# A change to a kernel

A Trainium2 kernel in raw Bass. Each change is traced through the code before it is run; then its result is given, and at the end why.

## The inputs

From the reference program:

~~~python
D_MODEL = 1024
BATCH = 1
SEQ = 512
DEPTH = 2
DEC_BATCH = 1
DEC_SEQ = 2048
PAST_LEN = 128
H_A = 6
HEAD_A = 64
A_W = H_A * HEAD_A
LORA_W = 64
LORA_A = 64
DECAY_SCALE = math.exp(-0.5)
H_B = 6
D_NOPE = 64
D_ROPE = 32
D_QK = D_NOPE + D_ROPE
D_V = 64
B_W = H_B * D_V
Q_RANK = 192
KV_RANK = 128
ROPE_THETA = 10000.0
Q_BLOCK = 128
C_GROUPS = 4
C_W = 256
C_GW = C_W // C_GROUPS
CHUNK = 128
D_MIX = A_W + B_W + C_W
CONV_W = 3
A_CONV_COLS = 3 * A_W + 2 * LORA_W + 2 * LORA_A
IN_COLS = A_CONV_COLS + A_W + Q_RANK + KV_RANK + D_ROPE + B_W + 3 * C_W
NORM_EPS = 1e-6
GN_EPS = 64e-5
kernel_name = "hybrid_rwkv7_mla_gmlp_encoder"
_drawn_inputs = setup_inputs
def setup_inputs(seed: int = 0) -> dict:
    key = jax.random.key(seed)
    ks = jax.random.split(key, 32)
    n = lambda i, shape: jax.random.normal(ks[i], shape, jnp.float32)
    D = D_MODEL
    conv_base = jnp.array([0.25, 1.0, 0.25], jnp.float32)[None, :, None]
    return {
        'x_prompt': n(0, (BATCH, SEQ, D)),
        'x_sample': n(1, (DEC_BATCH, DEC_SEQ, D)),
        'c_prompt': n(2, (BATCH, D)),
        'c_sample': n(3, (DEC_BATCH, D)),
        'norm_w': 1.0 + 0.02 * n(4, (DEPTH, D)),
        'ada_w': n(5, (DEPTH, D, 3 * D)) * (0.5 * D ** -0.5),
        'ada_b': 0.1 * n(6, (DEPTH, 3 * D)),
        'w_in': n(7, (DEPTH, D, IN_COLS)) * D ** -0.5,
        'conv_a': conv_base + 0.1 * n(8, (DEPTH, CONV_W, A_CONV_COLS)),
        'decay_w0': 0.5 * n(9, (DEPTH, 2, A_W)),
        'decay_up': n(10, (DEPTH, 2, LORA_W, A_W)) * (0.5 * LORA_W ** -0.5),
        'iclr_a0': 0.5 * n(11, (DEPTH, 2, A_W)),
        'iclr_up': n(12, (DEPTH, 2, LORA_A, A_W)) * (0.5 * LORA_A ** -0.5),
        'k_k': 0.85 + 0.05 * n(13, (DEPTH, A_W)),
        'k_a': 1.0 + 0.05 * n(14, (DEPTH, A_W)),
        'r_k': 0.1 * n(15, (DEPTH, H_A, HEAD_A)),
        'gn_w': 1.0 + 0.02 * n(16, (DEPTH, A_W)),
        'gn_b': 0.02 * n(17, (DEPTH, A_W)),
        'q_norm_w': 1.0 + 0.02 * n(18, (DEPTH, Q_RANK)),
        'w_uq': n(19, (DEPTH, Q_RANK, H_B * D_QK)) * Q_RANK ** -0.5,
        'kv_norm_w': 1.0 + 0.02 * n(20, (DEPTH, KV_RANK)),
        'w_ukv': n(21, (DEPTH, KV_RANK, H_B * (D_NOPE + D_V))) * KV_RANK ** -0.5,
        'qk_q_norm_w': 1.0 + 0.02 * n(22, (DEPTH, D_QK)),
        'qk_k_norm_w': 1.0 + 0.02 * n(23, (DEPTH, D_QK)),
        'sgu_ln_w': 1.0 + 0.02 * n(24, (DEPTH, C_W)),
        'sgu_ln_b': 0.02 * n(25, (DEPTH, C_W)),
        'w_s': n(26, (DEPTH, C_GROUPS, CHUNK, CHUNK)) * (0.5 * CHUNK ** -0.5),
        'b_s': 1.0 + 0.1 * n(27, (DEPTH, C_GROUPS, CHUNK)),
        'w_out': n(28, (DEPTH, D_MIX, D)) * D_MIX ** -0.5,
    }
def setup_inputs(seed=0):
    import zlib
    import numpy as np
    out = dict(_drawn_inputs(seed))
    spreads = {}
    factors = {'norm_w': 3.784,
     'decay_up': 3.206,
     'k_k': 200.0,
     'k_a': 3.819,
     'gn_w': 187.608,
     'gn_b': 190.743,
     'q_norm_w': 26.461,
     'w_uq': 3.477,
     'kv_norm_w': 29.683,
     'qk_q_norm_w': 29.965,
     'qk_k_norm_w': 27.729,
     'sgu_ln_w': 52.528,
     'sgu_ln_b': 48.112,
     'b_s': 12.842}
    for name, (base, spread) in spreads.items():
        noise = np.random.default_rng([zlib.crc32(name.encode()), seed]).standard_normal(out[name].shape)
        drawn = base * np.exp(spread * noise) if base else spread * noise
        out[name] = __import__('jax').numpy.asarray(drawn.astype(out[name].dtype))
    for name, factor in factors.items():
        out[name] = (out[name] * factor).astype(out[name].dtype)
    return out
~~~

## The kernel

This version passes the check below. Parts that the changes do not touch are left out, as marked.

~~~python
import itertools
import math
from contextlib import ExitStack, contextmanager
import numpy as np
import concourse.bass as bass
from concourse import mybir
F32 = mybir.dt.float32
ALU = mybir.AluOpType
ACT = mybir.ActivationFunctionType
AX = mybir.AxisListType
P = 128
D = 1024
KD = D // P
T0, T1 = 512, 2048
T = T0 + T1
# ... lines 16 to 18 left out
NT = T // P
LAYERS = 2
# ... lines 21 to 23 left out
NCONV = 11
NFB = NCONV + BA
WF = NFB * P
DECAY = math.exp(-0.5)
HB, DQK, DN, DR, DV = 6, 96, 64, 32, 64
QR, KVR = 192, 128
CW, CG, CGW = 256, 4, 64
Z_CQ, Z_CKV, Z_KR, Z_GB, Z_U, Z_V, Z_GC, WT = 0, 192, 320, 352, 736, 992, 1248, 1504
# ... lines 32 to 38 stand in the diff
def slot_of(kind, parity):
    return ((3, 2, 0, 1), (0, 1, 3, 2))[parity % 2][kind]
class Uses:
    def __init__(self, banks=8, base=0):
        self.order, self.at, self.n, self.banks, self.base = [], {}, {"act": 0, "dve": 0}, banks, base
    def add(self, label, engine):
        self.n[engine] += 1
        self.at[label] = len(self.order)
        self.order.append((engine, self.n[engine]))
# ... lines 48 to 67 left out
def stage(nc, names):
    ctx = ExitStack()
    sems = [ctx.enter_context(nc.semaphore(f"{n}_{next(STAGES)}")) for n in names.split()]
# ... lines 71 to 82 left out
    def wait(self, n=None):
        self.eng.wait_ge(self.sem, self.n if n is None else n)
def build(nc, d):
    ctx = ExitStack()
    with ctx:
        def sb(name, shape, c=ctx):
            return c.enter_context(nc.sbuf_tensor(name, shape, F32))
        ps = ctx.enter_context(nc.psum_tensor("ps", [P, 8, 512], F32))
# ... lines 91 to 95 left out
        ident = kc[:, K_ID:K_ID + P]
        sems = [dict(nc=nc, d=d, ps=ps, kc=kc, col=cols[l], amod=amod, eps=eps, ident=ident) for l in range(LAYERS)]
        wt_in = ctx.enter_context(nc.semaphore("wt_in"))
        wtb_in = ctx.enter_context(nc.semaphore("wtb_in"))
        late_in = ctx.enter_context(nc.semaphore("late_in"))
        rows0_in = ctx.enter_context(nc.semaphore("rows0_in"))
        blocks0_in = ctx.enter_context(nc.semaphore("blocks0_in"))
        h0_in = ctx.enter_context(nc.semaphore("h0_in"))
        z0_in = ctx.enter_context(nc.semaphore("z0_in"))
        g_sent = [ctx.enter_context(nc.semaphore(f"gate_piece_sent{n}")) for n in range(2)]
        piece_sent = [ctx.enter_context(nc.semaphore(f"piece_sent{n}")) for n in range(3)]
        tile0_in = ctx.enter_context(nc.semaphore("tile0_in"))
        last_head_sent = ctx.enter_context(nc.semaphore("last_head_sent"))
        last_group_sent = ctx.enter_context(nc.semaphore("last_group_sent"))
        first_in = ctx.enter_context(nc.semaphore("first_heads_in"))
        last_keys_sent = ctx.enter_context(nc.semaphore("last_keys_sent"))
        for l in range(LAYERS):
            later = ExitStack()
            with ExitStack() as tail:
# ... lines 115 to 119 left out
                src0 = tail.enter_context(nc.sbuf_tensor(f"src0_{l}", [P, TPG * D], F32))
                xc0 = tail.enter_context(nc.sbuf_tensor(f"xc0_{l}", [P, 2 * G], F32))
                step0 = (src0[:, 0:2 * BA * 10 * CH].rearrange("p (e m k t) -> p e m k t", e=2, m=BA, t=CH),
                         xc0[:, 0:4 * HA * SUB].rearrange("p (k s c) -> p k s c", k=2, s=2))
                with ExitStack() as tokens:
                    wt_a = tokens.enter_context(nc.sbuf_tensor(f"w_tokens{l}", [P, KD, G], F32))
                    wf_a = tokens.enter_context(nc.sbuf_tensor(f"w_both{l}", [P, KD, 2 * G], F32))
                    hT0 = tokens.enter_context(nc.sbuf_tensor(f"hT0_{l}", [P, KD, P], F32))
                    with nc.sbuf_tensor(f"w_features{l}", [P, KD, WF - 2 * G], F32) as wf_b:
                        feature_projection(l, wf_a, wf_b, wt_a, wt_in, wtb_in, hT0, h0_in, go, g_sent, st, src0, xc0, cols, sg, **sems[l])
                    token_projection(l, wt_a, wf_a, wt_in, wtb_in, hT0, h0_in, g_sent, go[1], st, piece_sent, zb, rope, z0_in, src0, xc0, step0, rows0_in, blocks0_in, **sems[l])
# ... lines 131 to 137 stand in the diff
                late = [weights.enter_context(nc.sbuf_tensor(f"{n}{l}", shape, F32))
                        for n, shape in (("w_out", [P, KD, D]), ("w_gating", [P, CG, P]), ("ln", [P, 2, CW]))]
                qk = weights.enter_context(nc.sbuf_tensor(f"qk{l}", [P, 2 * T], F32))
                oa0 = weights.enter_context(nc.sbuf_tensor(f"oa0{l}", [P, 2, HA * DH], F32))
                odd_out = weights.enter_context(nc.sbuf_tensor(f"odd_out{l}", [P, NT, DV], F32))
# ... lines 143 to 145 left out
                mla_attention(l, late, late_in, qk, odd_out, tile0, tile0_in, last_head_sent, last_group_sent, first, first_in, last_keys_sent, **sems[l])
                first_heads.close()
# ... lines 148 to 165 left out
def modulation_columns(v, ps, col, amod, summed):
    made = ps[:, BANK_M:BANK_M + 2, 0:16].rearrange("p c (b m s) -> p b s c m", b=2, s=2)
    column = lambda at: col[:, at:at + KD].rearrange("p (c m) -> p c m", c=2).unsqueeze(1).to_broadcast([P, 2, 2, 4])
    scale, shift = (amod[:, :, n, :].rearrange("p s (c m) -> p s c m", c=2) for n in range(2))
    v.tensor_tensor(scale, made[:, 1, :, :, :], column(C_ADAB + KD), ALU.add).then_inc(summed, 1)
    v.wait_ge(summed, 1)
    v.scalar_tensor_tensor(scale, scale, 1.0, column(C_NORM), ALU.add, ALU.mult).then_inc(summed, 1)
    v.tensor_tensor(shift, made[:, 0, :, :, :], column(C_ADAB), ALU.add).then_inc(summed, 1)
def feature_projection(l, wf_a, wf_b, wt_a, wt_in, wtb_in, hT0, h0_in, go, g_sent, st, src0, xc0, cols, sg, nc, d, ps, kc, col, amod, eps, ident):
# ... lines 175 to 188 left out
    with ExitStack() as ctx:
        def sb(name, shape):
            return ctx.enter_context(nc.sbuf_tensor(f"feat{l}_" + name, shape, F32))
# ... lines 192 to 207 left out
        with stage(nc, "x_in zeroed square_sums roots normed turned_in modulated copied c11 combined products sums t_made edges centre tapped conv kept0 kept1 o0 o1 o2 o3 first0 first1 first2 first3 "
# ... lines 209 to 211 left out
            kept, o_sent = (kept0, kept1), (o0, o1, o2, o3)
            pieces_sent = lambda n, count: 16 * (l * len(range(n, BA * NG, 2)) + count)
            first, rows_of = (first0, first1, first2, first3), d["x"] if l == 0 else d["xs"]
            part, wf_in = (part0, part1, part2, part3, part4, part5), (wf0, wf1, wf2, wf3, wf4)
# ... lines 216 to 239 left out
            def _(sp):
# ... lines 241 to 247 left out
                def store_conv(g, m):
                    n = NCONV * g + m
                    sp.wait_ge(conv, n + 1)
                    sp.dma_start(d["zf"][m * P:(m + 1) * P, g * G + 1:g * G + 1 + width(g)], co[n % NO][:, 0:width(g)]).then_inc(o_sent[n % NO], 16)
# ... lines 252 to 258 left out
                if l == 0:
                    for n in range(KD):
                        if n >= NA:
                            sp.wait_ge(used, n - NA + 1)
                        sp.dma_start(ada[n % NA], d["ada_w"][:, n, 0:2 * D]).then_inc(part[n % NA], 16)
# ... lines 264 to 268 left out
                for g in range(NG):
# ... lines 270 to 276 left out
                    for m in range(NCONV):
# ... lines 278 to 280 left out
                        if g == NG - 1 and m == 2 * FREED + 1:
                            sp.wait_ge(products, made_by_pe(NPAIR * g + FREED, p4))
# ... lines 283 to 297 left out
                for i in range(NO):
                    sp.wait_ge(o_sent[i], 16 * len(range(i, NCONV * NG, NO)))
            @block.gpsimd
            def _(p):
                def root(g):
# ... lines 303 to 305 left out
                    p.tensor_scalar(ss[:, 1, :], ss[:, 0, :], 1.0 / D, 1e-6, ALU.mult, ALU.add).then_inc(roots, 1)
                    p.wait_ge(roots, 2 * g + 1)
                    p.tensor_tensor(ss[:, 2, :], ss[:, 1, :], eps[:, 0:1].to_broadcast([P, TPG]), ALU.pow).then_inc(roots, 1)
                def weight_sums(n):
# ... lines 310 to 316 left out
                    if n >= 2:
                        p.wait_ge(products, made_by_pe(n - 2, p3))
# ... lines 319 to 350 left out
            def _(a):
                def square(g, j):
                    if g:
                        a.wait_ge(x_in, 16 * g)
                        a.wait_ge(roots, 2 * g)
# ... lines 356 to 360 left out
                def middle(g, m):
                    n = NCONV * g + m
                    a.wait_ge(edges, n + 1)
                    if n >= NO:
                        a.wait_ge(o_sent[n % NO], 16 * (n // NO))
                    a.activation(co[n % NO][:, 0:width(g)], z[n % NS][:, 1:1 + width(g)], ACT.Copy,
                                 scale=col[:, C_CONV + NCONV + m:C_CONV + NCONV + m + 1]).then_inc(centre, 1)
# ... lines 368 to 380 left out
                if l == 0:
                    a.wait_ge(made, 1)
                    for b in range(2):
                        a.activation(mrows[64:66, 512 * b:512 * (b + 1)], ps[64:66, BANK_M + b, :], ACT.Copy).then_inc(rows_s, 1)
                for n in range(NG * NPAIR + 1):
                    g, i = divmod(n, NPAIR)
                    if n < NG * NPAIR:
                        a.wait_ge(products, made_by_pe(n, p1))
                        if n >= 2:
                            a.wait_ge(combined, made_by_dve(n - 2, v_21))
                        a.activation(u[n % 2][:, :], ps[:, BANK_A, 0:HN], ACT.Copy).then_inc(copied, 1)
# ... lines 392 to 396 left out
                    if n < NG * NPAIR:
                        a.wait_ge(products, made_by_pe(n, p2))
                        output_free(a, g, 2 * i)
                        a.activation(output(g, 2 * i)[:, 0:HN], ps[:, BANK_A, 0:HN], ACT.Copy).then_inc(c11, 1)
# ... lines 401 to 404 left out
            def _(v):
                def normalise(g):
                    v.wait_ge(roots, 2 * g + 2)
                    for j in range(TPG):
                        v.tensor_scalar(x[:, j, :], x[:, j, :], ss[:, 2, j:j + 1], None, ALU.mult).then_inc(normed, 1)
                def modulate(g, k):
                    v.wait_ge(turned_in, KD * g + k + 1)
                    if g >= 2 and k == 0:
                        v.wait_ge(products, made_by_pe(NPAIR * (g - 1) - 1, p4))
# ... lines 414 to 416 left out
                def token_sums(g, which):
                    quarter = lambda r, c: hT[g % 2][:, HK * r:HK * (r + 1), HN * c:HN * (c + 1)]
                    v.wait_ge(modulated, KD * (g + 1))
                    for q in which:
                        if g:
                            v.wait_ge(products, made_by_pe(NPAIR * g - 1, (p5, p6, p7, p4)[q]))
# ... lines 423 to 581 left out
def token_projection(l, wt_a, wt_b, wt_in, wtb_in, hT0, h0_in, gate_piece_sent, go1, st, piece_sent, zb, rope, z0_in, src0, xc0, step0, rows0_in, blocks0_in, nc, d, ps, kc, col, amod, eps, ident):
# ... lines 583 to 595 left out
        for pair in range(2):
# ... lines 597 to 616 left out
    with ExitStack() as ctx:
        def sb(name, shape):
            return ctx.enter_context(nc.sbuf_tensor(f"prep{l}_" + name, shape, F32))
# ... lines 620 to 640 left out
        with stage(nc, "up h_in0 h_in1 h_in2 rk_in0 rk_in1 val_in low_in ga_in z_filled z_out "
# ... lines 642 to 772 left out
            def _(a):
# ... lines 774 to 784 left out
                def powers(g, e):
                    a.wait_ge(decayed, 2 * g + e + 1)
                    at = 1 if e == 0 else 0
                    a.activation(pw[:, :, :, at:at + CH], ip[:, :, :].rearrange("p m (c t) -> p m c t", t=CH), ACT.Exp, scale=-DECAY).then_inc(inverse, 1)
                    a.activation(ip[:, :, :], ip[:, :, :], ACT.Exp, scale=DECAY).then_inc(inverse, 1)
                def blocks_out(g, e):
                    if g:
                        a.wait_ge(l_sent, 16 * 2 * TPG * g)
                    for pair in range(2):
                        u = ("L", g, e, pair, 1)
                        a.wait_ge(filled, uses.ready(u))
                        b0 = uses.bank(("L", g, e, pair, 0))
# ... lines 797 to 801 left out
                        last.then_inc(act_out, 2)
                def turn(g):
                    a.wait_ge(solved, g + 1)
                    a.activation(M[:, :, :].rearrange("p c (h i) -> p c h i", h=2), Z[:, :, :].rearrange("p i (h c) -> p c h i", h=2), ACT.Copy).then_inc(turned, 1)
                def blend(g, e):
                    a.wait_ge(mixed, 2 * g + e + 1)
                    for m in range(BA):
                        a.activation(aa[:, m, :], aa[:, m, :], ACT.Identity, scale=col[:, C_KA + m:C_KA + m + 1], bias=km[:, m:m + 1]).then_inc(blended, 1)
                a.wait_ge(ready, 1)
                for g in range(NG):
# ... lines 812 to 815 left out
                    for b in range(BA):
                        a.activation(kk[:, b, :], rk_in[g % 2][:, BA + b, :], ACT.Copy, scale=col[:, C_KK + b:C_KK + b + 1]).then_inc(keys, 1)
# ... lines 818 to 825 left out
                    a.activation(norm[:, :], ps[0:NR, uses.bank(("norm", g, 0)), :], ACT.Sqrt).then_inc(act_out, 2)
# ... lines 827 to 864 left out
            def _(pe):
# ... lines 866 to 882 left out
                def bank_free(u):
                    f = uses.former(u)
                    if f:
                        pe.wait_ge(act_out if f[0] == "act" else dve_out, f[1])
# ... lines 887 to 891 left out
                def blocks(g, e):
                    pe.wait_ge(scaled_out, 2 * g + e + 1)
                    for pair in range(2):
                        bank_free(("L", g, e, pair, 0))
                        bank_free(("L", g, e, pair, 1))
                        b0 = uses.bank(("L", g, e, pair, 0))
                        for j in range(2):
                            for m in range(BA):
                                for p in range(2):
                                    t0 = (2 * pair + j) * P + CH * p
# ... lines 902 to 955 left out
            def _(v):
# ... lines 957 to 964 left out
                def decay_sums(g, e):
                    one = 0 if e == 0 else CH
                    v.wait_ge(act_out, uses.emptied(("w", g, e, BA - 1))[1])
# ... lines 968 to 976 left out
                def direction(g, e):
# ... lines 978 to 980 left out
                    v.wait_ge(act_out, uses.emptied(("a", g, e, BA - 1))[1])
# ... lines 982 to 984 left out
                    if n:
                        eb, gb = (n - 1) % 2, (n - 1) // 2
                        v.wait_ge(dir_sent[eb], 16 * 2 * (gb + 1))
                        v.wait_ge(filled, uses.ready(("L", gb, eb, 1, 1)))
# ... lines 989 to 1027 left out
                v.tensor_scalar(km[:, :], col[:, C_KA:C_KA + BA], -1.0, 1.0, ALU.mult, ALU.add).then_inc(ready, 1)
                for m in range(BA):
                    v.tensor_scalar(rkb[:, m, :], kc[:, K_BD:K_BD + P], col[:, C_RK + m:C_RK + m + 1], None, ALU.mult).then_inc(ready, 1)
                v.wait_ge(ready, 1 + BA)
                for g in range(NG):
# ... lines 1033 to 1036 left out
                    v.wait_ge(act_out, uses.emptied(("norm", g, 1))[1])
# ... lines 1038 to 1072 left out
def scan_blocks(sp, d, q, xc, arrived):
    for s in range(2):
        for p in range(2):
            e = p ^ s
            t0 = scan_tile(q, e) * P + CH * p
            for kind in range(2):
                rows = ((kind * 2 + e) * NG + t0 // G) * BA * (G // SUB)
                blocks = d["xi"][rows:rows + BA * (G // SUB), :].rearrange("(q n) (i c) -> (n i) q c", q=BA, i=SUB)
                sp.dma_start(xc[slice(CH * p, CH * p + CH), kind, s, :].rearrange("p (q c) -> p q c", q=BA), blocks[t0 % G:t0 % G + CH, :, :]).then_inc(arrived, 16)
def rwkv_scan(l, piece_sent, zb, rope, z0_in, step0, rows0_in, blocks0_in, first, qT, first_in, last_keys_sent, nc, d, ps, kc, col, amod, eps, ident):
# ... lines 1083 to 1087 left out
    def tile(q, e):
        return q if e == 0 else NT - 1 - q
# ... lines 1090 to 1098 left out
    def step(q):
        nxt = q + 1
        more = nxt < NT
        T = [[("T", nxt, m)] if more else [] for m in range(BA)]
        A = [[("A", nxt, m)] if more else [] for m in range(BA)]
# ... lines 1104 to 1109 left out
    last_q = NT - 1
    order = [("T", 0, m) for m in range(BA)] + [("A", 0, m) for m in range(BA)] + [("C", 0)]
    order += solve(0) + [("QKV", 0, 0)] + applied(0) + [("QKV", 0, 1)]
    for q in range(NT):
        order += step(q)
    order += [("QK", last_q, 0), ("QK", last_q, 1)]
    by_act = ("T", "Y", "XT", "KV", "U0", "W1", "R", "C", "QKV", "QK")
# ... lines 1117 to 1128 stand in the diff
                user[b] = [order[n - 1], u]
            continue
        at[u] = number[u]
        if u[0] in singles:
            banks = [min(range(8), key=lambda b: used_at[b])]
# ... lines 1134 to 1139 left out
    with ExitStack() as ctx:
        def sb(name, shape):
            return ctx.enter_context(nc.sbuf_tensor(f"scan{l}_" + name, shape, F32))
# ... lines 1143 to 1159 left out
        tw = sb("tw", [P, 2, 2, HB, DR])
# ... lines 1161 to 1163 left out
        qks = [sb(f"qk{n}", [P, NH2, DQK]) for n in range(2)]
        sn = sb("sn", [P, 2, NH2])
        va = sb("va", [P, HB, DV + 1])
        work = sb("work", [P, NH2 * DQK])
        sq = work[:, :].rearrange("p (h f) -> p h f", f=DQK)
        rt = work[:, 0:2 * NH2 * DR].rearrange("p (n h f) -> p n h f", n=2, h=NH2)
# ... lines 1170 to 1178 stand in the diff
            emptied = {"act": act_out, "dve": dve_out}
            def wait_z(eng, q):
                if q == 0:
                    eng.wait_ge(z0_in, 32 * (l + 1))
                else:
                    eng.wait_ge(z_in[q % 2], 32 * (q // 2 + q % 2))
            def wait_for(eng, *label):
                name, n = emptied_by[label]
                eng.wait_ge(emptied[name], n)
            def wait_pe(eng, *label):
                eng.wait_ge(filled, at[label] + 1)
            @block.sync
            def _(sp):
# ... lines 1192 to 1195 left out
                def load_z(q):
                    if q == NT - 1:
                        for n in range(3):
                            sp.wait_ge(piece_sent[n], 16 * (l + 1) * NT)
                    rows = slice(q * P, (q + 1) * P)
                    sp.dma_start(zb[:, q % 2, :], d["zt"][rows, 0:Z_GB]).then_inc(z_in[q % 2], 16)
# ... lines 1202 to 1208 stand in the diff
                def store_out(q):
                    wait_for(sp, "O", q)
                    for s in range(2):
                        for p in range(2):
                            e = p ^ s
                            row = e * T + tile(q, e) * P + CH * p
                            sp.dma_start(d["oa"][row:row + CH, :], out[q % 2][HALF[1 - p], s, :]).then_inc(o_sent[q % 2], 16)
# ... lines 1216 to 1218 left out
                for side in range(2):
                    w0 = R_QKW + side * DQK + DN
                    sp.dma_start(wr[:, 0, side, :], d["rows"][l:l + 1, w0:w0 + DR].to_broadcast([P, DR])).then_inc(loaded, 16)
# ... lines 1222 to 1224 left out
                for q in range(NT):
                    if q and q + 1 < NT:
                        sp.wait_ge(rotated, q)
                        load_z(q + 1)
                    if q + 2 < NT:
# ... lines 1230 to 1233 left out
                        sp.wait_ge(spread, 3 * q + 3)
                        load_rows(q + 2)
                        load_blocks(q + 2)
                    store_values(q)
# ... lines 1238 to 1244 stand in the diff
                sp.wait_ge(o_sent0, 64 * (NT // 2))
                sp.wait_ge(o_sent1, 64 * (NT // 2))
                sp.wait_ge(va_sent, 16 * NT)
            @block.gpsimd
            def _(p):
# ... lines 1250 to 1270 left out
                def weighted_tables(q):
                    wait_z(p, q)
                    if q:
                        p.wait_ge(rotated, q)
# ... lines 1275 to 1277 left out
                    last.then_inc(tables, 1)
                def latent_roots(q):
                    p.wait_ge(c_sums, q + 1)
                    p.tensor_scalar(ss[:, 1, q % 2, :], ss[:, 0, q % 2, :], 1e-6, None, ALU.add).then_inc(c_roots, 1)
                    p.wait_ge(c_roots, 2 * q + 1)
                    p.tensor_tensor(ss[:, 0, q % 2, :], ss[:, 1, q % 2, :], eps[:, 0:2], ALU.pow).then_inc(c_roots, 1)
                def head_roots(q):
                    p.wait_ge(summed, q + 1)
                    p.tensor_scalar(sn[:, 1, :], sn[:, 0, :], 1e-6, None, ALU.add).then_inc(roots, 1)
                    p.wait_ge(roots, 2 * q + 1)
                    p.tensor_tensor(sn[:, 0, :], sn[:, 1, :], eps[:, 0:1].to_broadcast([P, NH2]), ALU.pow).then_inc(roots, 1)
# ... lines 1289 to 1295 left out
                p.tensor_scalar(signed[:, :, 0, :], turned[:, :, 1, :], -1.0, None, ALU.mult).then_inc(weighted, 1)
                p.tensor_copy(signed[:, :, 1, :], turned[:, :, 0, :]).then_inc(weighted, 1)
                p.wait_ge(weighted, 2)
# ... lines 1299 to 1306 left out
            def _(a):
                def head_squares(q):
                    a.wait_ge(rope_keys, q + 1)
                    wait_for(a, "QKV", q, 1)
                    if q:
                        a.wait_ge(rotated, q)
                    a.activation(sq, qks[q % 2][:, :, :], ACT.Square, scale=DQK ** -0.5).then_inc(squared, 1)
                def c_squares(q):
                    wait_z(a, q)
                    if q:
                        a.wait_ge(c_sums, q)
                    a.activation(csq[:, 0:QR], zb[:, q % 2, 0:QR], ACT.Square, scale=QR ** -0.5, accum_out=ss[:, 0, q % 2, 0:1])
                    a.activation(csq[:, QR:], zb[:, q % 2, QR:QR + KVR], ACT.Square, scale=KVR ** -0.5,
                                 accum_out=ss[:, 0, q % 2, 1:2]).then_inc(c_sums, 1)
                a.wait_ge(zeroed, 3)
                c_squares(0)
                for u in order:
# ... lines 1324 to 1329 stand in the diff
                        (m,) = rest
                        if q >= 2:
                            wait_pe(a, "O", q - 2)
                        a.activation(tok[q % 2][:, :, m, :, :].rearrange("p e k t -> p e (k t)"), pair(u, 512), ACT.Copy).then_inc(act_out, 1)
                    elif name == "Y":
                        a.activation(Y[:, :, :].rearrange("p h i -> p (h i)"), b1[:, 0:HA * SUB], ACT.Copy).then_inc(act_out, 1)
                    elif name == "XT":
                        for s in range(2):
                            for p in range(2):
                                into, _, cols_ = off_block(s, p)
                                last = a.activation(XT[q % 2][into, s, :, cols_], b1[into, 0:HA * SUB].rearrange("p (h c) -> p h c", c=SUB), ACT.Copy, scale=-1.0)
                        last.then_inc(act_out, 1)
                    elif name == "KV":
                        if q >= 2:
                            wait_pe(a, "U0", q - 2)
                        a.activation(kv[q % 2][:, :, :, :].rearrange("p s h i -> p s (h i)"), pair(u, HA * CH), ACT.Copy).then_inc(act_out, 1)
                    elif name == "U0":
                        if q:
                            wait_for(a, "U", q - 1, 1)
                        a.activation(u0[:, :, :, :].rearrange("p s h i -> p s (h i)"), pair(u, HA * CH), ACT.Copy, scale=-1.0).then_inc(act_out, 1)
                    elif name == "W1":
                        a.activation(src[q % 3][:, :, :, 1:9:7, :].rearrange("p e m c i -> p c (e m) i"), pair(u, HA * CH).rearrange("p c (n i) -> p c n i", i=CH), ACT.Copy, scale=-1.0).then_inc(act_out, 1)
                    elif name == "R":
# ... lines 1353 to 1359 left out
                        last.then_inc(act_out, 1)
# ... lines 1361 to 1364 left out
                    elif name == "C":
# ... lines 1366 to 1369 left out
                        a.activation(cT[:, 0, :], b1[:, 0:P], ACT.Copy, scale=col[:, C_QN:C_QN + 1])
                        a.activation(cT[0:QR - P, 1, :], b1[0:QR - P, P:2 * P], ACT.Copy, scale=col[0:QR - P, C_QN + 1:C_QN + 2])
                        a.activation(cT[:, 2, :], b1[:, 2 * P:3 * P], ACT.Copy, scale=col[:, C_KVN:C_KVN + 1]).then_inc(act_out, 1)
                    elif name == "QKV":
                        (n,) = rest
                        a.wait_ge(c_roots, 2 * q + 2)
                        rq, rkv = ss[:, 0, q % 2, 0:1], ss[:, 0, q % 2, 1:2]
# ... lines 1377 to 1383 stand in the diff
                                a.wait_ge(va_sent, 16 * q)
# ... lines 1385 to 1396 stand in the diff
                v.memset(S[0][:, :, :, :], 0.0).then_inc(zeroed, 1)
                v.memset(cT[:, :, :], 0.0).then_inc(zeroed, 1)
                v.memset(va[:, :, :], 1.0).then_inc(zeroed, 1)
# ... lines 1400 to 1406 stand in the diff
                    v.tensor_reduce(sn[:, 0, :], sq, AX.X, ALU.add).then_inc(summed, 1)
                def scale_heads(q):
                    v.wait_ge(roots, 2 * q + 2)
                    qk = qks[q % 2]
                    ch.link(v.tensor_tensor(qk[:, :, :], qk[:, :, :], sn[:, 0, :].unsqueeze(2).to_broadcast([P, NH2, DQK]), ALU.mult))
                def rotate(q):
                    part = qks[q % 2][:, :, DN:DQK]
                    turned = part.rearrange("p h (x f) -> p h x f", x=2)[:, :, ::-1, :]
                    v.wait_ge(tables, q + 1)
                    ch.wait()
                    sides = lambda n: tw[:, n, :, :, :].rearrange("p s h f -> p (s h) f")
                    v.tensor_tensor(rt[:, 0, :, :], part, sides(0), ALU.mult)
                    ch.link(v.tensor_tensor(rt[:, 1, :, :].rearrange("p h (x f) -> p h x f", x=2), turned,
# ... lines 1420 to 1425 stand in the diff
                        continue
                    if name == "R":
                        (s,) = rest
                        if q:
                            wait_for(v, "O", q - 1)
# ... lines 1431 to 1434 left out
                        continue
# ... lines 1436 to 1472 left out
                    elif name == "O":
                        if q >= 2:
                            v.wait_ge(o_sent[q % 2], 64 * (q // 2))
                        wait_for(v, "R", q, 0)
                        wait_for(v, "R", q, 1)
# ... lines 1478 to 1482 left out
                    if u == ("U", last_q, 1):
                        head_sums(last_q)
                    if name == "A" and q and rest == [2]:
                        head_sums(q - 1)
                    if name == "O":
                        if q < last_q:
# ... lines 1489 to 1494 stand in the diff
            def _(pe):
# ... lines 1496 to 1502 stand in the diff
                    b0 = bank_of[u]
                    b = ps[:, b0, :]
                    x, t, mt = src[q % 3], tok[q % 2], mats[q % 2]
                    if name == "T":
                        (m,) = rest
# ... lines 1508 to 1588 left out
                    elif name == "C":
# ... lines 1590 to 1592 left out
                        last = pe.transpose(b[:, 2 * P:3 * P], zb[:, q % 2, QR:QR + KVR], ident)
                    elif name == "QKV":
                        (n,) = rest
                        wait_for(pe, "C", q)
                        pe.wait_ge(loaded, 64)
                        for k in range(2):
                            b = ps[:, b0 + k, :]
                            if n == 0:
                                w = slice(k * 3 * DQK, (k + 1) * 3 * DQK)
                                pe.matmul(b[:, 0:3 * DQK], cT[:, 0, :], wuq[:, 0, w], start=True, stop=False)
# ... lines 1603 to 1613 stand in the diff
    NSLOT = 1 + T1 // P
    GROUPS = 1 + T1 // G
    KB0, KB1 = T0 // P, T1 // P
    NPART = P // SUB
    slots = [(h, s) for h in range(HB) for s in range(NSLOT)]
# ... lines 1619 to 1654 left out
    with ExitStack() as ctx:
        def sb(name, shape):
            return ctx.enter_context(nc.sbuf_tensor(f"att{l}_" + name, shape, F32))
# ... lines 1658 to 1677 left out
        with stage(nc, "in0 in1 second_in v_in0 v_in1 scored maxed masked max_folded negated exps flipped summed o_out folded inverted normed sent0 sent1 zeroed fold_in chain") as (
# ... lines 1679 to 1681 left out
            def _(sp):
                def load_queries(h, c0, c1, sem):
                    sp.dma_start(heads_in[h % 2][0:DQK, Q0 + c0:Q0 + c1], d["qkt"][h * DQK:(h + 1) * DQK, c0:c1]).then_inc(sem, 16)
                def load_keys(h, c0, c1, sem):
                    sp.dma_start(heads_in[h % 2][0:DQK, K0 + c0:K0 + c1], d["qkt"][(HB + h) * DQK:(HB + h + 1) * DQK, c0:c1]).then_inc(sem, 16)
                def load_v(h):
                    for c in range(NPART):
                        r = slice(SUB * c, SUB * (c + 1))
                        for n0, n1, t0, keys in ((0, KB0, 0, T0 // NPART), (KB0, NT, T0, T1 // NPART)):
                            rows = d["va"][t0 + keys * c:t0 + keys * (c + 1), h * (DV + 1):h * (DV + 1) + DV]
                            sp.dma_start(Vs[h % 2][r, n0:n1, :], rows.rearrange("(n p) c -> p n c", p=SUB)).then_inc(v_in[h % 2], 16)
                def load_tile0():
                    oa0, z0, x0, gn, bn, gate = tile0
                    for e in range(2):
                        sp.dma_start(oa0[:, e, :], d["oa"][e * T:e * T + P, :]).then_inc(tile0_in, 16)
                    sp.dma_start(z0, d["zt"][0:P, Z_GB:WT]).then_inc(tile0_in, 16)
                    sp.dma_start(x0, (d["x"] if l == 0 else d["xs"])[0:P, :]).then_inc(tile0_in, 16)
                    sp.dma_start(gn, d["gn"][:, 0:G].rearrange("(m p) t -> p m t", p=P)).then_inc(tile0_in, 16)
                    sp.dma_start(bn, d["bn"][:, 0:G].rearrange("(m p) t -> p m t", p=P)).then_inc(tile0_in, 16)
# ... lines 1701 to 1707 stand in the diff
                load_queries(1, 0, T, arrived[1])
                load_keys(1, 0, T, arrived[1])
                load_v(1)
                wo, ws, ln = late
                sp.dma_start(ws[:, :, :], d["w_s"][l * P:(l + 1) * P, :].rearrange("p (g n) -> p g n", g=CG)).then_inc(late_in, 16)
# ... lines 1713 to 1719 left out
                for h in range(HB):
                    if h + 2 < HB:
# ... lines 1722 to 1724 left out
                        sp.wait_ge(summed, GROUPS * (h + 1))
# ... lines 1726 to 1729 left out
                    for k in range(GROUPS):
                        if h == HB - 1 and k == GROUPS - 2:
                            sp.wait_ge(scored, 2 * NSLOT * HB)
# ... lines 1733 to 1736 left out
                sp.wait_ge(sent0, 16 * STORES * ((HB + 1) // 2))
                sp.wait_ge(sent1, 16 * STORES * (HB // 2 - 1))
            @block.tensor
            def _(pe):
# ... lines 1741 to 1775 left out
                def weigh(g, i):
                    h, k = divmod(g, GROUPS)
                    if i == 0:
                        if k == 0:
                            pe.wait_ge(v_in[h % 2], 16 * 2 * NPART * (h // 2 + 1))
                        pe.wait_ge(flipped, last_chunk[g] + 1)
# ... lines 1782 to 1791 left out
                    if final_pair((g, i)):
                        last.then_inc(summed, 1)
# ... lines 1794 to 1818 left out
            def _(a):
                def exponentials(m):
                    h, s = slots[m // 2]
                    k, n, b0 = group_of(m) % GROUPS, units_of(m), banks_of(m)
                    if m >= 4:
                        a.wait_ge(flipped, m - 3)
# ... lines 1825 to 1832 left out
                for m in range(2, len(due) + 2):
                    for g in summed_in(m - 1):
                        a.wait_ge(summed, g + 1)
                        if g >= 2:
                            a.wait_ge(normed, g - 1)
                        a.activation(oT[:, g % 2, :], ps[:, BANK_O, 0:QH], ACT.Copy).then_inc(o_out, 1)
# ... lines 1839 to 1841 left out
            def _(v):
# ... lines 1843 to 1846 left out
                def maxima(m):
                    n, b0 = units_of(m), banks_of(m)
                    v.wait_ge(scored, m + 1)
                    v.tensor_reduce(mx[:, m % 2, 0:n], ps[:, b0:b0 + 2, :].rearrange("p b (u k) -> p (b u) k", u=n // 2), AX.X, ALU.max).then_inc(maxed, 1)
# ... lines 1851 to 1859 left out
                def flip(m):
                    h, s = slots[m // 2]
                    g, n = group_of(m), units_of(m)
                    before = buffer_user_before(g)
                    if before is not None:
                        v.wait_ge(summed, before + 1)
                    v.wait_ge(exps, m + 1)
                    c0 = 2 * P * (m % 2) if s == 0 else P * ((s - 1) % TPG) + 2 * SUB * (m % 2)
                    into = turned_to(g)[:, :, c0:c0 + SUB * n].rearrange("p k (u q) -> p u k q", q=SUB)
                    v.transpose(into, pr[:, m % 4, :].rearrange("p (u k q) -> p u k q", u=n, q=SUB)).then_inc(flipped, 1)
# ... lines 1870 to 1892 left out
def out_projection(l, late, late_in, tile0, tile0_in, last_head_sent, last_group_sent, odd_out, cols, sg, nc, d, ps, kc, col, amod, eps, ident):
# ... lines 1894 to 1898 left out
    order = []
# ... lines 1900 to 1909 left out
    with ExitStack() as ctx:
        def sb(name, shape):
            return ctx.enter_context(nc.sbuf_tensor(f"fin{l}_" + name, shape, F32))
# ... lines 1913 to 1927 left out
        with stage(nc, "in0 in1 in2 in3 rest0 rest1 rest2 rest3 gates silu yb_s filled act_out dve_out stats rsv lnd yc_s cent squared vars rsn ya_s added chain sent0 sent1 sent2 sent3 "
# ... lines 1929 to 1932 left out
            arrived, rest, sent = (in0, in1, in2, in3), (rest0, rest1, rest2, rest3), (sent0, sent1, sent2, sent3)
# ... lines 1934 to 1946 left out
            def _(sp):
                def load_own(n):
# ... lines 1949 to 1953 left out
                    sp.dma_start(x[b][:, :], residual_of[rows, :]).then_inc(rest[b], 16)
                def load_heads(n):
                    sp.dma_start(ob[n % TPG][:, :], d["ob"][n * P:(n + 1) * P, :]).then_inc(rest[n % TPG], 16)
# ... lines 1957 to 1984 left out
            def _(a):
                def turned_out(u):
                    name, n = u
                    b0, nb = (3, 3) if name == "yb" else (6, 2)
                    a.wait_ge(filled, uses.ready(u))
                    a.activation(yT[n % TPG][:, b0:b0 + nb, :].rearrange("p b t -> p (b t)"), ps[:, uses.bank(u), 0:nb * P], ACT.Copy).then_inc(act_out, 1)
                for n in range(NT):
# ... lines 1992 to 1996 left out
                    a.activation(oa[b][:, 1, :], oa[b][:, 0, :], ACT.Square, scale=DH ** -0.5).then_inc(squared, 1)
# ... lines 1998 to 2012 left out
            def _(v):
# ... lines 2014 to 2037 left out
                def gate_b(n):
                    b, k = here(n)
                    v.wait_ge(silu, n + 1)
                    v.wait_ge(rest[b], 32 * k - (16 if b == 0 else 0))
                    v.tensor_tensor(ob[b][:, :], ob[b][:, :], z[b][:, 0:BW], ALU.mult).then_inc(yb_s, 1)
                def variance(n):
                    v.wait_ge(squared, n + 1)
# ... lines 2045 to 2104 left out
            def _(pe):
# ... lines 2106 to 2115 left out
                for u in order:
# ... lines 2117 to 2125 left out
                    elif name == "p":
# ... lines 2127 to 2137 left out
                        if more and c[0] == 0 and n == FIRST + KD:
                            last.then_inc(filled, 1)
                            pe.wait_ge(rows_s, 4)
                            modulation_turned(pe, ps, mrows, ident).then_inc(turned, 1)
# ... lines 2142 to 2148 left out
def shape_constants():
# ... lines 2150 to 2177 left out
    rope = np.concatenate([np.cos(ang), np.cos(ang), np.sin(ang), np.sin(ang)], axis=1).astype(np.float32)
    return k, rope
def kernel(**i):
    import concourse.bacc as _bacc
    from concourse.bass_utils import run_bass_kernel_spmd as _run
    a = {n: np.asarray(v) for n, v in i.items()}
    L = LAYERS
    def cols(v):
        v = v.reshape(L, -1, P)
        return v.transpose(0, 2, 1)
# ... lines 2188 to 2195 stand in the diff
    rows = np.concatenate([a["ada_b"], a["qk_q_norm_w"], a["qk_k_norm_w"],
                           a["sgu_ln_w"], a["sgu_ln_b"]], axis=1)
    wuq = np.concatenate([a["w_uq"], np.zeros((L, 2 * P - QR, HB * DQK), np.float32)], axis=1)
    arrays = {
        "x": np.concatenate([a["x_prompt"][0], a["x_sample"][0]], axis=0),
        "c": np.stack([a["c_prompt"][0], a["c_sample"][0]]).reshape(2, KD, P).transpose(2, 1, 0),
        "consts": consts, "rope": rope, "cols": col.reshape(L * P, C_ALL), "rows": rows,
        "ada_w": a["ada_w"].reshape(L * KD, P, 3 * D), "w_f": w_f.reshape(L * KD, P, WF),
        "w_t": a["w_in"][:, :, WF:].reshape(L * KD, P, WT), "w_out": a["w_out"].reshape(L * KD, P, D),
        "decay_up": a["decay_up"].reshape(L * P, BA * P), "iclr_up": a["iclr_up"].reshape(L * P, BA * P),
# ... lines 2206 to 2223 left out
~~~

## The check

Each version is built for the chip and then run in the instruction-level simulator with its race detector on. The run must end, and the outputs must be finite and agree with the reference within bounds. A version can fail by a data race, a semaphore race, a deadlock, NaN or inf, wrong values, a read of memory that it has not written, or a refusal by the build. The simulator fills memory that was never written with NaN and refuses most reads of bytes that still belong to an earlier tile. The race detector takes semaphore waits and drains, with what follows from them, as order. Queue order serves between TensorE's matmuls and transposes, except in the row-tile case below; on another engine it does not order a compute instruction's write after an earlier compute instruction's read, whatever the distance. It also counts as data races, when nothing orders them, two engines on one PSUM bank and 32-partition quadrant, reads included; two matmuls from different row tiles of one tiling mode into one bank and quadrant; and two Pool instructions in which different Q7 cores both read or both write the same 16 partitions, the cores being counted from each operand's start partition. A wait on an engine's compute instruction covers its earlier compute instructions. Most reads of SBUF or PSUM bytes last written under another tensor's name are refused, padding included.

## Change 1, to the kernel above

~~~diff
--- before.py
+++ after.py
@@ -32,7 +32,7 @@
 SUB = 32
 SCW = BA * 4 * CH
 C_NORM, C_CONV, C_W0, C_A0, C_KK, C_KA, C_RK, C_GNW, C_GNB, C_QN, C_KVN, C_BS, C_QKW, C_ADAB, C_ALL = np.cumsum(
-    [0, 8, 33, 6, 6, 3, 3, 3, 3, 3, 2, 1, 4, 2, 16]).tolist()
+    [0, 8, 33, 6, 6, 3, 3, 3, 3, 3, 2, 1, 4, 4, 16]).tolist()
 R_ADAB, R_QKW, R_LNW, R_LNB, R_ALL = np.cumsum([0, 3 * D, 2 * DQK, CW, CW]).tolist()
 K_ID, K_BD, K_MA, K_KX, K_BX, K_RST, K_HS, K_HT, K_Q, K_NS, K_ALL = np.cumsum(
     [0, 128, 128, 512, 4 * CH, SUB, 512, BA * (32 * (BA - 1) + HA), P, SUB, P // SUB]).tolist()
@@ -131,7 +131,7 @@
                 first_heads = ExitStack()
                 keys0 = later.enter_context(nc.sbuf_tensor(f"keys0_{l}", [P, T], F32, side="right"))
                 queries0 = first_heads.enter_context(nc.sbuf_tensor(f"queries0_{l}", [P, T0 + G], F32, side="right"))
-                qT = first_heads.enter_context(nc.sbuf_tensor(f"qT{l}", [DQK, 2 * HB, P], F32, side="right"))
+                qT = first_heads.enter_context(nc.sbuf_tensor(f"qT{l}", [P, 2, 2 * HB, DQK // SUB, SUB], F32, side="right"))
                 first = (queries0, keys0)
                 rwkv_scan(l, piece_sent, zb, rope, z0_in, step0, rows0_in, blocks0_in, first, qT, first_in, last_keys_sent, **sems[l])
             with ExitStack() as weights:
@@ -1117,12 +1117,14 @@
     singles = ("Y", "XT", "S", "C")
     at, emptied_by, bank_of, bank_before = {}, {}, {}, {}
     counts, user, used_at = {"act": 0, "dve": 0}, [[] for _ in range(8)], [-1] * 8
-    products = [u for u in order if u[0] != "R"]
+    products = [u for u in order if u[0] not in ("R", "QK")]
     number = {u: n for n, u in enumerate(products)}
     for n, u in enumerate(order):
         eng = "act" if u[0] in by_act and u[::2] != ("R", 0) else "dve"
         counts[eng] += 1
         emptied_by[u] = (eng, counts[eng])
+        if u[0] == "QK":
+            continue
         if u[0] == "R":
             at[u], bank_of[u] = at[order[n - 1]], bank_of[order[n - 1]]
             for b in (bank_of[u], bank_of[u] + 1):
@@ -1170,9 +1172,9 @@
         def pair(u, n):
             return ps[:, bank_of[u]:bank_of[u] + 2, 0:n]
         with stage(nc, "zeroed loaded rows_in0 rows_in1 rows_in2 blocks_in0 blocks_in1 z_in0 z_in1 filled act_out dve_out spread ends_in pend_m "
-                       "o_sent0 o_sent1 chain va_sent qk_sent c_sums c_roots rope_keys squared tables weighted summed roots rotated") as (
+                       "o_sent0 o_sent1 chain va_sent qk_sent c_sums c_roots rope_keys squared tables weighted summed roots rotated flipped") as (
                 block, zeroed, loaded, rows_in0, rows_in1, rows_in2, blocks_in0, blocks_in1, z_in0, z_in1, filled, act_out, dve_out, spread, ends_in, pend_m,
-                o_sent0, o_sent1, chain, va_sent, qk_sent, c_sums, c_roots, rope_keys, squared, tables, weighted, summed, roots, rotated):
+                o_sent0, o_sent1, chain, va_sent, qk_sent, c_sums, c_roots, rope_keys, squared, tables, weighted, summed, roots, rotated, flipped):
             rows_in, blocks_in = (rows_in0, rows_in1, rows_in2), (blocks_in0, blocks_in1)
             z_in = (z_in0, z_in1)
             o_sent = (o_sent0, o_sent1)
@@ -1202,7 +1204,10 @@
                     sp.dma_start(rope[:, q % 2, :], d["rope"][rows, :]).then_inc(z_in[q % 2], 16)
                 def store_keys(q):
                     wait_for(sp, "QK", q, 1)
-                    sp.dma_start(d["qkt"].rearrange("(h f) t -> f h t", f=DQK)[:, :, q * P:(q + 1) * P], qT[:, :, :]).then_inc(qk_sent if q < last_q else last_keys_sent, 16)
+                    for c in range(P // SUB):
+                        t0 = q * P + SUB * c
+                        sp.dma_start(d["qkt"].rearrange("(j f) t -> f j t", f=SUB)[:, :, t0:t0 + SUB], qT[SUB * c:SUB * (c + 1), q % 2, :, :, :].rearrange("p h k t -> p (h k) t")).then_inc(
+                            qk_sent if q < last_q else last_keys_sent, 16)
                 def store_values(q):
                     wait_for(sp, "QKV", q, 1)
                     sp.dma_start(d["va"][q * P:(q + 1) * P, :], va[:, :, :].rearrange("p h c -> p (h c)")).then_inc(va_sent, 16)
@@ -1238,7 +1243,7 @@
                     if q:
                         store_keys(q - 1)
                     store_out(q)
-                sp.wait_ge(qk_sent, 16 * last_q)
+                sp.wait_ge(qk_sent, 64 * last_q)
                 sp.dma_start(first[0][0:DQK, :], d["qkt"][0:DQK, 0:T0 + G]).then_inc(first_in, 16)
                 sp.dma_start(first[1][0:DQK, 0:last_q * P], d["qkt"][HB * DQK:(HB + 1) * DQK, 0:last_q * P]).then_inc(first_in, 16)
                 store_keys(last_q)
@@ -1324,6 +1329,14 @@
                     name, q, *rest = u
                     if emptied_by[u][0] != "act":
                         continue
+                    if name == "QK":
+                        (n,) = rest
+                        a.wait_ge(flipped, q + 1)
+                        for k in range(DN // SUB):
+                            part = qT[:, q % 2, HB * n:HB * (n + 1), k, :]
+                            last = a.activation(part, part, ACT.Copy, scale=col[:, C_QKW + 2 * n + k:C_QKW + 2 * n + k + 1])
+                        last.then_inc(act_out, 1)
+                        continue
                     wait_pe(a, *u)
                     b1 = ps[:, bank_of[u], :]
                     if name == "T":
@@ -1377,7 +1390,7 @@
                         qk = qks[q % 2]
                         if n == 0:
                             if q >= 2:
-                                wait_pe(a, "QK", q - 2, 1)
+                                a.wait_ge(flipped, q - 1)
                             a.activation(qk[:, 0:HB, :].rearrange("p (n h) f -> p n (h f)", n=2), pair(u, 3 * DQK), ACT.Copy, scale=rq).then_inc(act_out, 1)
                         else:
                             if q:
@@ -1385,12 +1398,6 @@
                             b = pair(u, 3 * P).rearrange("p n (h f) -> p n h f", f=P)
                             a.activation(va[:, :, 0:DV].rearrange("p (n h) f -> p n h f", n=2), b[:, :, :, DN:P], ACT.Copy, scale=rkv)
                             a.activation(qk[:, HB:NH2, 0:DN].rearrange("p (n h) f -> p n h f", n=2), b[:, :, :, 0:DN], ACT.Copy, scale=rkv).then_inc(act_out, 1)
-                    elif name == "QK":
-                        (n,) = rest
-                        if n == 0 and q:
-                            a.wait_ge(qk_sent, 16 * q)
-                        a.activation(qT[:, HB * n:HB * (n + 1), :].rearrange("p (k h) t -> p k (h t)", k=2), pair(u, 3 * P)[0:DQK, :, :], ACT.Copy,
-                                     scale=col[0:DQK, C_QKW + n:C_QKW + n + 1]).then_inc(act_out, 1)
             @block.vector
             def _(v):
                 ch = Chain(v, chain)
@@ -1400,7 +1407,7 @@
                 def shared_keys(q):
                     wait_z(v, q)
                     if q >= 2:
-                        wait_pe(v, "QK", q - 2, 1)
+                        v.wait_ge(flipped, q - 1)
                     v.tensor_copy(qks[q % 2][:, HB:NH2, DN:DQK], zb[:, q % 2, Z_KR:Z_KR + DR].unsqueeze(1).to_broadcast([P, HB, DR])).then_inc(rope_keys, 1)
                 def head_sums(q):
                     v.wait_ge(squared, q + 1)
@@ -1420,6 +1427,11 @@
                                             sides(1).rearrange("p h (x f) -> p h x f", x=2), ALU.mult))
                     ch.wait()
                     v.tensor_tensor(part, rt[:, 0, :, :], rt[:, 1, :, :], ALU.add).then_inc(rotated, 1)
+                def flip(q):
+                    v.wait_ge(rotated, q + 1)
+                    if q >= 2:
+                        v.wait_ge(qk_sent, 64 * (q - 1))
+                    v.transpose(qT[:, q % 2, :, :, :].rearrange("p h k t -> p (h k) t"), qks[q % 2][:, :, :].rearrange("p h (k f) -> p (h k) f", f=SUB)).then_inc(flipped, 1)
                 for u in order:
                     name, q, *rest = u
                     if emptied_by[u][0] != "dve":
@@ -1489,6 +1501,7 @@
                             shared_keys(q + 1)
                         scale_heads(q)
                         rotate(q)
+                        flip(q)
                     if u == ("A", 0, BA - 1):
                         shared_keys(0)
             @block.tensor
@@ -1496,7 +1509,7 @@
                 pe.wait_ge(zeroed, 3)
                 for u in order:
                     name, q, *rest = u
-                    if name == "R":
+                    if name in ("R", "QK"):
                         continue
                     for f in bank_before[u]:
                         wait_for(pe, *f)
@@ -1603,11 +1616,6 @@
                                 last = pe.matmul(b[:, 0:3 * DQK], cT[:, 1, :], wuq[:, 1, w], start=False, stop=True)
                             else:
                                 last = pe.matmul(b[:, 0:3 * P], cT[:, 2, :], wkv[:, k * 3 * P:(k + 1) * 3 * P], start=True, stop=True)
-                    elif name == "QK":
-                        (n,) = rest
-                        pe.wait_ge(rotated, q + 1)
-                        for h in range(HB):
-                            last = pe.transpose(ps[0:DQK, b0 + h // 3, (h % 3) * P:(h % 3 + 1) * P], qks[q % 2][:, HB * n + h, :], ident)
                     last.then_inc(filled, 1)
 def mla_attention(l, late, late_in, qk, odd_out, tile0, tile0_in, last_head_sent, last_group_sent, first, first_in, last_keys_sent, nc, d, ps, kc, col, amod, eps, ident):
     SCALE = DQK ** -0.5
@@ -1701,7 +1709,7 @@
                     for s in range(2):
                         sp.dma_start(gate[:, s, :], d["gate"][s:s + 1, :].to_broadcast([P, D])).then_inc(tile0_in, 16)
                 sp.dma_start(fold[:, :], d["consts"][:, K_Q:K_ALL]).then_inc(fold_in, 16)
-                sp.wait_ge(last_keys_sent, 16 * (l + 1))
+                sp.wait_ge(last_keys_sent, 64 * (l + 1))
                 sp.dma_start(first[1][0:DQK, T - P:T], d["qkt"][HB * DQK:(HB + 1) * DQK, T - P:T]).then_inc(second_in, 16)
                 load_queries(0, T0 + G, T, arrived[0])
                 load_v(0)
@@ -2188,8 +2196,7 @@
     w_f = np.concatenate([a["w_in"][:, :, 0:NCONV * P], a["w_in"][:, :, NCONV * P:NFB * P]], axis=2)
     qn = np.concatenate([a["q_norm_w"], np.zeros((L, 2 * P - QR), np.float32)], axis=1)
     consts, rope = shape_constants()
-    qkw = np.ones((L, P, 2), np.float32)
-    qkw[:, 0:DN, 0], qkw[:, 0:DN, 1] = a["qk_q_norm_w"][:, 0:DN], a["qk_k_norm_w"][:, 0:DN]
+    qkw = np.concatenate([np.tile(a[w][:, 0:DN].reshape(L, DN // SUB, SUB).transpose(0, 2, 1), (1, P // SUB, 1)) for w in ("qk_q_norm_w", "qk_k_norm_w")], axis=2)
     col = np.concatenate([cols(a["norm_w"]), cols(a["conv_a"]), cols(a["decay_w0"]),
                           cols(a["iclr_a0"]), cols(a["k_k"]), cols(a["k_a"]), cols(a["r_k"]), cols(a["gn_w"]),
                           cols(a["gn_b"]), cols(qn), cols(a["kv_norm_w"]), cols(a["b_s"]), qkw, cols(a["ada_b"][:, 0:2 * D])], axis=2)
~~~

### Trace

1. Hunks in order.
 - `C_ALL` cumsum: the QKW width goes 2 -> 4, so C_ADAB and C_ALL move by 2.
 - `qT`: `[96, 12, 128]` becomes `[P, 2, 12, 3, 32]`, right side, two parities.
 - Bank planner: "QK" leaves `products` and gets no `at`, `bank_of` or banks; it keeps its `emptied_by` number.
 - Stage: new semaphore `flipped`.
 - `store_keys`: one DMA becomes four, each +16 on `qk_sent` (or `last_keys_sent`).
 - SP tail wait: 16 -> 64 * last_q.
 - ACT: a new "QK" branch scales qT in place; QKV's wait becomes `flipped`; the old QK branch is removed.
 - DVE: `shared_keys` waits `flipped`; a new `flip(q)` follows `rotate(q)`.
 - PE: skips "QK"; its transposes go.
 - Attention: `last_keys_sent` wait becomes 64*(l+1).
 - Host: `qkw` is rebuilt with four columns.

2. Columns. The offsets reach C_QKW after 8+33+6+6+3+3+3+3+3+2+1+4 = 75, then C_ADAB = 79 and C_ALL = 95. The host array per weight is `reshape(L, 2, 32).transpose(0, 2, 1)`, i.e. [L,32,2], tiled by four to [L,128,2]; two of them make 4 columns. Column 2n+k at partition 32c+f holds weight 32k+f, which is what `C_QKW + 2 * n + k` reads. The widths agree.

3. Does the block transpose give the right layout? VectorE's transpose turns independent 32x32 blocks. Its input is qks as [128, 36, 32], token 32c+t on the partition, feature f within block (h,k). The output has partition 32c+f, column t. `store_keys` takes partitions 32c..32c+31 as f, (h k) as j and 32 tokens from `q * P + SUB * c`; DRAM row is j*32+f = 96h+32k+f. Source and destination are both [32, 36, 32]. Values land properly. The rope block k=2 is left unscaled, as the old `qkw` held ones there. `range(DN // SUB)` is 0, 1, so exactly the nope part is scaled.

4. Counting of `filled`. PE now skips R and QK, and `number` enumerates `products` without both, so at[u]+1 matches the one increment per product. Does any printed line still ask for at[("QK",...)]? The three former waits (`wait_pe(a, "QK", ...)`, `wait_pe(v, "QK", ...)`, and `wait_pe(a, *u)`) are replaced or passed by the `continue`. The R rule uses `order[n - 1]`; the order inside `step` is left out, but R reads the bank of its predecessor, so a QK there would have made no sense before. `act_out` gets one increment per QK through `last.then_inc(act_out, 1)`, as `counts` expects.

5. `qks` reuse. ACT's QKV for q=2 waits flipped >= 1, i.e. flip(0) has read qks[0]; for q=19 it waits 18, i.e. flip(17). `shared_keys` does the same. The flip itself waits `rotated, q + 1`, and `rotate` had waited the chain for scale_heads, so both parts of qks are written and visible. The read side is ordered.

6. ACT scale in place. For q=0, `a.wait_ge(flipped, 1)` puts both scalings after the flip. Within an instruction the same elements are read and written. `store_keys(0)` waits QK(0,1), the last of the four, which covers the earlier ones and, through `flipped`, the unscaled k=2 block. So the DMA sees finished bytes.

7. Now qT reuse: does `flip(q)` wait for the reader of the same parity? It has `if q >= 2: v.wait_ge(qk_sent, 64 * (q - 1))`. For q=2 that is 64: store 0, four DMAs of 16. For q=3 it is 128: stores 0 and 1. The total fits if the first 64 increments can come only from store 0. What holds store 1 back until store 0 has landed?

8. Follow SP. Iteration 1 issues store_keys(0), then store_out(1). Iteration 2 runs load_z(3) after rotated >= 2, the row loads after a `spread` wait, store_values(2) after QKV(2,1), then store_keys(1) after QK(1,1). None of these printed waits names `qk_sent`. QK(1,1) on ACT waits flipped >= 2, that is flip(1); flip(1) has q=1 and so waits on no store at all. So no wait traced here keeps store 1's four DMAs from being started while store 0's four are still in flight, all eight incrementing `qk_sent`.

9. Could flip(2) run before store 1 is started, making the wait clean? flip(2) comes on DVE after O(2) and rotate(2). QK(1)'s own wait names only flip(1). Since `order` appends just QK of last_q after the loop, QK(q-1) lies in step(q); its exact place is left out. SP places store_keys(1) before store_out(2), the one that waits for O(2), and no printed line makes QK(1) wait for flip(2) or makes store 1 wait for anything that follows flip(2). On the waits traced here, eight DMAs and one count may therefore meet the wait of 64.

10. Does the queue save it? The Trainium skill's DMA page says completion is not FIFO per issuing engine, that each engine's increment comes as its own share lands, and that two DMAs in flight on one semaphore can pass an earlier DMA's threshold early; it asks for one semaphore per in-flight slot. With 32 outer partitions in each of these stores, all 16 engines take part, and if both stores are in flight, their increments from store 1 can fill in for those missing from store 0. Same issuing queue alone gives these increments no order.

11. A middle trip repeats it: flip(10) waits 576 for stores 0..8. Store 9 needs QK(9,1), thus flip(9), which knew only stores 0..7 (512). On the waits traced here, stores 8 and 9 may overlap, and 576 may be met with part of store 8 missing and part of store 9 counted. The removed ACT line `a.wait_ge(qk_sent, 16 * q)` had kept every store finished before the next tile's QK was written; the double buffer removed that, yet `qk_sent` stayed single. The neighbouring double buffers `o_sent[q % 2]` and `z_in[q % 2]` have a semaphore per parity.

12. Remaining places. SP's tail wait of 64*19 = 1216 is the sum of every store 0..18, so it is exact. `last_keys_sent` gets 64 per layer from one store, exact at 64*(l+1). No cycle shows: flip(2) needs store 0, which SP issues in iteration 1 before anything that depends on flip(2). qT grows from 6144 to 9216 bytes per partition; the whole sum cannot be formed here. The transpose is fp32 in SBUF, both sides starting at partition 0.

13. Weighing: layout, scales, counts and PSUM planning hold. The single `qk_sent` count, waited at an intermediate value by flip(2) onward while two stores may be in flight, is a wait that different increments can meet. The overwrite of qT under a running store is the consequence and would be reported, if at all, as a data race; the semaphore fault is met first. A semaphore race is forecast.

Verdict before the run: it fails with a semaphore race (chance of passing: 7 in 100).

### Result

The version failed with a semaphore race.

~~~text
SemaphoreRace: DVE (I-10444) waits for semaphore $226 qk_sent_109 >= 1152, which can be met by SP (I-7773) (incremented it to 1104), SP (I-7774) (incremented it to 1120), SP (I-7775) (incremented it to 1136), SP (I-7776) (incremented it to 1152) and also by SP (I-7785) (incremented it to 1168), SP (I-7786) (incremented it to 1184), SP (I-7787) (incremented it to 1200), SP (I-7788) (incremented it to 1216): on hardware the wait may pass after either.
~~~

## Trying a fix

Steps 8 to 11 found it. The message shows `flip(19)`: its wait 64 * 18 = 1152 counts store 17 (1104 to 1152), while store 18 supplies 1168 to 1216 on the same `qk_sent`. Each parity of `qT` needs its own semaphore, with both drained at the SP tail.

~~~diff
--- before.py
+++ after.py
@@ -1173,7 +1173,8 @@
             return ps[:, bank_of[u]:bank_of[u] + 2, 0:n]
         with stage(nc, "zeroed loaded rows_in0 rows_in1 rows_in2 blocks_in0 blocks_in1 z_in0 z_in1 filled act_out dve_out spread ends_in pend_m "
-                       "o_sent0 o_sent1 chain va_sent qk_sent c_sums c_roots rope_keys squared tables weighted summed roots rotated flipped") as (
+                       "o_sent0 o_sent1 chain va_sent qk_sent0 qk_sent1 c_sums c_roots rope_keys squared tables weighted summed roots rotated flipped") as (
                 block, zeroed, loaded, rows_in0, rows_in1, rows_in2, blocks_in0, blocks_in1, z_in0, z_in1, filled, act_out, dve_out, spread, ends_in, pend_m,
-                o_sent0, o_sent1, chain, va_sent, qk_sent, c_sums, c_roots, rope_keys, squared, tables, weighted, summed, roots, rotated, flipped):
+                o_sent0, o_sent1, chain, va_sent, qk_sent0, qk_sent1, c_sums, c_roots, rope_keys, squared, tables, weighted, summed, roots, rotated, flipped):
+            qk_sent = (qk_sent0, qk_sent1)
             rows_in, blocks_in = (rows_in0, rows_in1, rows_in2), (blocks_in0, blocks_in1)
             z_in = (z_in0, z_in1)
@@ -1208,5 +1209,5 @@
                         t0 = q * P + SUB * c
                         sp.dma_start(d["qkt"].rearrange("(j f) t -> f j t", f=SUB)[:, :, t0:t0 + SUB], qT[SUB * c:SUB * (c + 1), q % 2, :, :, :].rearrange("p h k t -> p (h k) t")).then_inc(
-                            qk_sent if q < last_q else last_keys_sent, 16)
+                            qk_sent[q % 2] if q < last_q else last_keys_sent, 16)
                 def store_values(q):
                     wait_for(sp, "QKV", q, 1)
@@ -1244,5 +1245,6 @@
                         store_keys(q - 1)
                     store_out(q)
-                sp.wait_ge(qk_sent, 64 * last_q)
+                for n in range(2):
+                    sp.wait_ge(qk_sent[n], 64 * len(range(n, last_q, 2)))
                 sp.dma_start(first[0][0:DQK, :], d["qkt"][0:DQK, 0:T0 + G]).then_inc(first_in, 16)
                 sp.dma_start(first[1][0:DQK, 0:last_q * P], d["qkt"][HB * DQK:(HB + 1) * DQK, 0:last_q * P]).then_inc(first_in, 16)
@@ -1431,5 +1433,5 @@
                     v.wait_ge(rotated, q + 1)
                     if q >= 2:
-                        v.wait_ge(qk_sent, 64 * (q - 1))
+                        v.wait_ge(qk_sent[q % 2], 64 * (q // 2))
                     v.transpose(qT[:, q % 2, :, :, :].rearrange("p h k t -> p (h k) t"), qks[q % 2][:, :, :].rearrange("p h (k f) -> p (h k) f", f=SUB)).then_inc(flipped, 1)
                 for u in order:
~~~

Before `flip(q)` the stores of its parity number `q // 2`, and the next one, store q, needs QK(q, 1) and so follows this wait. The tail asks 640 and 576 for ten even and nine odd stores; store 19 uses `last_keys_sent`. One more semaphore is needed, with the numbering near 226 of the 256 on the core, of which some are reserved. A value or race fault hidden by the first message remains possible, but the trace of layout and reuse supports a pass. Chance of passing: 87 in 100.

The patched version passed the check.

The pass confirms that a semaphore per parity closes the reported race, and no second fault showed in the simulator; the patched version was not run on a chip. The patch cures the fault: each wait counts stores of one parity only, and two stores may still overlap. It costs one more semaphore. The tail waits were not tested alone. `va_sent` may stay single, since QKV waits for the previous value store.

## Why change 1 failed

The rule is the check's, and the Trainium skill's DMA page agrees: two DMAs in flight on one semaphore can fill each other's count. Before the change ACT ran `a.wait_ge(qk_sent, 16 * q)` before it wrote QK(q,0), which kept one store in flight. A chip could let `flip(19)` overwrite keys still being read (not run).

The trace in hindsight. Steps 7 to 10 decided it. Recounted, their 64 and 128, step 11's 576 and step 12's 1216 hold, as do the 75, 79 and 95 of the columns and 6144 to 9216 bytes.

Step 13's "from flip(2) onward" goes beyond the evidence: the message names only the wait of `flip(19)`. Steps 8, 9 and 11, for earlier tiles, pass by left-out lines and the left-out place of QK in `step`; the waits of the earlier flips came before that of `flip(19)` and brought no report, so the ambiguous counts that they suspect there are not borne out.

The patched version settles the layout, column, space and deadlock doubts for the simulator.

To carry over. When a single buffer becomes a double buffer, check whether its DMA completion semaphore was split too: a wait for an earlier store's total is unsafe if a later store on the same semaphore is ordered neither after that wait nor after the landing of the stores that the wait counts.
